# A change to a kernel

A Trainium2 kernel in Tile for eight cores. Each change is traced through the code before it is run; then its result is given, and at the end why.

## The inputs

From the reference program:

~~~python
D_MODEL = 1024
BATCH = 1
SEQ = 2048
DEPTH = 1
EPS = 1e-6
CONV_WIDTH = 4
MIX_WIDTH = 2 * D_MODEL
ATT_HEAD_DIM = 64
ATT_WIDTH = MIX_WIDTH // 4
ATT_HEADS = ATT_WIDTH // ATT_HEAD_DIM
Q_BLOCK = 128
SSD_HEAD_DIM = 64
SSD_WIDTH = MIX_WIDTH // 2
SSD_HEADS = SSD_WIDTH // SSD_HEAD_DIM
SSD_GROUPS = 2
SSD_STATE = 128
SSD_CHUNK = 128
SSD_CONV_DIM = SSD_WIDTH + 2 * SSD_GROUPS * SSD_STATE
DT_MIN = 0.001
DT_MAX = 0.1
LRU_WIDTH = MIX_WIDTH // 4
LRU_BLOCKS = 8
LRU_BLOCK_DIM = LRU_WIDTH // LRU_BLOCKS
LRU_C = 8.0
IN_SIZES = (ATT_WIDTH, ATT_WIDTH, ATT_WIDTH, ATT_WIDTH, ATT_HEADS,
            SSD_WIDTH, SSD_CONV_DIM, SSD_HEADS,
            LRU_WIDTH, LRU_WIDTH)
D_IN = sum(IN_SIZES)
kernel_name = 'hymba_fox_ssd_rglru_hybrid'
~~~

## The kernel

This version passes the check below. Parts that the changes do not touch are left out, as marked.

~~~python
import math
import concourse.bass as bass
from concourse import mybir
from concourse.libnrt import PhysicalAddress, get_dma_mask_from_physical, logical_to_physical_core_id
AF = mybir.ActivationFunctionType
ALU = mybir.AluOpType
AX = mybir.AxisListType
BF = mybir.dt.bfloat16
F32 = mybir.dt.float32
GROUPS = [list(range(8))]
NEG = -30000.0
PLACE = {0: (0, 0), 1: (1, 0), 2: (1, 1), 3: (0, 1)}
BLOCK = {v: k for k, v in PLACE.items()}
C_Q, C_K, C_V, C_ZA, C_F = 0, 512, 1024, 1536, 2048
C_ZS, C_XS, C_BC, C_DT, C_XL, C_ZL = 2056, 3080, 4104, 4616, 4632, 5144
def input_shard_spec():
    s = ("core_a", "core_b", "hbm")
    return {
# ... lines 19 to 25 left out
        "lru_b_a": (None, s),
        "lru_w_x": (None, s, None, None),
# ... lines 28 to 36 stand in the diff
        wk = es.enter_context(tc.sbuf_pool(name="wk", bufs=2))
        psG = es.enter_context(tc.psum_pool(name="psG", bufs=4))
# ... lines 39 to 42 left out
        def bcast(ap, shape):
            return ap.to_broadcast(shape)
        nosync = mybir.DependencyInfo(mybir.DependencyClass.NoSync, mybir.DependencyReason.DATA)
# ... lines 46 to 59 stand in the diff
        table_gate("natural_log_exp_and_others")
        pid = nc.sync.partition_id()
        x_sb = sb.tile([128, 2, 1024], BF, name="x_sb")
        for t in range(2):
            for ph in range(2):
                nc.sync.dma_start(
                    out=x_sb[ph * 64:(ph + 1) * 64, t, :],
                    in_=ins["x"][0][bass.ds(pid * 64 + BLOCK[t, ph] * 512, 64), :],
                )
        g_bc = sb.tile([128, 1024], BF, name="g_bc", tag="g_bc")
        nc.scalar.dma_start(out=g_bc[:], in_=ins["norm_g"][0:1, :].to_broadcast([128, 1024]))
        w_in = ins["w_in"][0].rearrange("(k p) c -> p k c", p=128)
        vlast = [None]
        def load_w(name, segs, width, after=None):
            w = sb.tile([128, 8, width], BF, name=name, tag=name)
            o = 0
            for base, n in segs:
                d = nc.sync.dma_start(out=w[:, :, o:o + n], in_=w_in[:, :, bass.ds(pid * n + base, n)])
                if after is not None:
                    tc.add_manual_dep(d.ins, after.ins.name, sync, reason="load order")
# ... lines 80 to 84 left out
        cwT = ins["ssd_conv_w"][0].rearrange("k c -> c k")
        cbT = ins["ssd_conv_b"][:, :].rearrange("o c -> c o")
# ... lines 87 to 91 left out
        WV = load_w("WV", [(C_V, 64), (C_F, 1), (C_DT, 2)], 67)
# ... lines 93 to 105 left out
        Wg = small("Wg", 128)
        dma(out=Wg[64:128, 0:64], in_=ins["lru_w_x"][0, 0])
        dma(out=Wg[64:128, 64:128], in_=ins["lru_w_a"][0, 0])
        bg = small("bg", 1)
        dma(out=bg[0:64, :], in_=col(ins["lru_b_x"]))
        dma(out=bg[64:128, :], in_=col(ins["lru_b_a"]))
# ... lines 112 to 116 left out
        for h in range(2):
            dma(out=dsk[h * 64:(h + 1) * 64, :], in_=ins["ssd_d"][:, h:h + 1].to_broadcast([64, 1]))
        ng = small("ng", 8)
        dma(out=ng[:], in_=ins["ssd_norm_g"][0].rearrange("(r p) -> p r", p=128))
        def tri(name, keep, fill, base_val, mult, step, op):
            t = sb.tile([128, 128], BF, name=name)
            nc.gpsimd.memset(t[:], keep)
            nc.gpsimd.affine_select(out=t[:], in_=t[:], compare_op=op, fill=fill, base=base_val,
                                    pattern=[[step, 128]], channel_multiplier=mult)
            return t
        ident = tri("ident", 1.0, 0.0, 0, 1, -1, ALU.is_equal)
        qa = sb.tile([128, 2048], BF, name="qa")
        ka = sb.tile([128, 2048], BF, name="ka")
        vo = sb.tile([128, 16, 128], BF, name="vo")
        raw2 = sb.tile([128, 4 + 2048], BF, name="raw2", tag="raw2")
        raw1 = sb.tile([128, 4 + 2048], BF, name="raw1", tag="raw1")
        cpad = sb.tile([128, 16, 70], BF, name="cpad")
        wpad = [sb.tile([128, 4, 70], BF, name=f"wpad{i}") for i in range(2)]
        ones = sb.tile([128, 128], BF, name="ones")
        on512 = sb.tile([128, 128], BF, name="on512")
# ... lines 137 to 143 stand in the diff
        ONE2 = 1.0019378662109375
        vm(ones[:].bitcast(F32), ONE2)
        vm(on512[:], 0.25 / 512)
        vm(qa[64:69, :].bitcast(F32), ONE2)
        vm(cpad[:].rearrange("p c j -> p (c j)").bitcast(F32), ONE2)
        for i in range(2):
            vm(wpad[i][:].rearrange("p c j -> p (c j)").bitcast(F32), ONE2)
        vm(vo[:].bitcast(F32)[:, :, 32:64], ONE2)
        vm(raw2[:, 0:4], 0.0)
        vm(raw1[:, 0:4], 0.0)
        vm(Wg[0:64, :], 0.0)
        vm(onesf[:], 1.0)
        vm(fp[:, 1, 0:1], 0.0)
        ss = sb.tile([128, 2], F32, name="ss")
        rs = sb.tile([128, 2], F32, name="rs")
# ... lines 159 to 185 stand in the diff
            incs = [cc.remote_dma_broadcast_einops(uu[p][:], xps[p][:], remote_sem=cc.sems[p],
                                                   repeat="R p k i -> S p k R i") for p in range(4)]
            for p in range(4):
                cc.wait_inc(cc.sems[p], incs[p], acquire=[uu[p][:]])
        uT = [t[:].rearrange("p k r i -> p k (r i)") for t in uu]
        R = slice(64, 128)
        tri_le = tri("tri_le", 1.0, 0.0, 0, -1, 1, ALU.is_ge)
        tri_gt = tri("tri_gt", 1.0, 0.0, 0, 1, -1, ALU.is_gt)
        maskS = tri("maskS", 0.0, NEG, 0, 1, -1, ALU.is_ge)
        maskT = tri("maskT", 0.0, NEG, 0, -1, 1, ALU.is_ge)
        qkgs = sb.tile([128, 1], F32, name="qkgs")
        pts = nc.gpsimd.tensor_scalar
        def pmul(o, i, c):
            pts(out=o, in0=i, scalar1=c, scalar2=1.0, op0=ALU.mult, op1=ALU.mult)
        pmul(qkgs[0:64, :], qkg[0:64, :], 0.125)
        pmul(qkgs[64:128, :], qkg[64:128, :], 1.0)
        cf2 = sb.tile([128, 5], F32, name="cf2")
        cf1 = sb.tile([128, 5], F32, name="cf1")
        nc.gpsimd.tensor_copy(out=cf2[:], in_=cw2[:])
        nc.gpsimd.tensor_copy(out=cf1[:], in_=cw1[:])
# ... lines 206 to 209 left out
        aexp = sb.tile([128, 2], F32, name="aexp")
        diagD = sb.tile([128, 128], BF, name="diagD")
        ngf = sb.tile([128, 8], F32, name="ngf")
        dskf = sb.tile([128, 1], F32, name="dskf")
        def late_params():
            act(t_ab[R, 0:1], lam[R, :], AF.Abs)
            act(t_ab[R, 1:2], t_ab[R, 0:1], AF.Exp, scale=-1.0)
            act(t_ab[R, 2:3], t_ab[R, 1:2], AF.Ln, bias=1.0)
            act(aexp[:], al[:], AF.Exp)
            pts(out=t_ab[R, 3:4], in0=lam[R, :], scalar1=-1.0, scalar2=0.0, op0=ALU.mult, op1=ALU.max)
            nc.gpsimd.tensor_tensor(out=t_ab[R, 3:4], in0=t_ab[R, 3:4], in1=t_ab[R, 2:3], op=ALU.add)
            pmul(sp4[R, 0:1], t_ab[R, 3:4], 4.0)
            pmul(sp4[R, 1:2], t_ab[R, 3:4], -4.0)
            pmul(aexp[:], aexp[:], -1.0)
        def later_params():
            for cd, cf in ((cd2, cf2),):
                for j in range(4):
                    pts(out=cd[:, j, :], in0=ident[:], scalar1=cf[:, j:j + 1], scalar2=1.0, op0=ALU.mult, op1=ALU.mult)
            pmul(bgh[:], bg[:], 0.5)
            pmul(dskf[:], dsk[:], 1.0)
            pmul(ngf[:], ng[:], 0.5)
            pts(out=diagD[:], in0=ident[:], scalar1=dskf[:], scalar2=1.0, op0=ALU.mult, op1=ALU.mult)
        post = [sb.tile([128, 1024], BF, name=f"post{h}") for h in range(2)]
        xsS = sb.tile([128, 2048], BF, name="xsS")
        szA = sb.tile([128, 2048], BF, name="szA")
        szS = sb.tile([128, 2048], BF, name="szS")
        z3 = sb.tile([128, 16, 3], F32, name="z3")
# ... lines 237 to 262 stand in the diff
        def qk_proj(b):
# ... lines 264 to 292 stand in the diff
            v_proj(b)
            qk_norm(b)
            if b == 1:
                W4 = load_w("W4", [(C_ZA, 64), (C_ZL, 64)], 128, after=vlast[0])
                W3 = load_w("W3", [(C_ZS, 128)], 128)
            if b == 2:
                late_params()
                rawproj(W2, raw2, 0)
# ... lines 301 to 315 stand in the diff
        nc.gpsimd.tensor_copy(out=adx[:], in_=adt[:].unsqueeze(3).to_broadcast([128, 16, 2, 64]))
        segs = []
        for b in range(4):
            seg = sb.tile([128, 4, 2, 128], BF, name="seg", tag="seg", bufs=2)
            nc.gpsimd.tensor_tensor(out=seg[:].rearrange("p c h s -> p (c h) s"),
                                    in0=tri_gt[:].unsqueeze(1).to_broadcast([128, 8, 128]),
                                    in1=adf[:, b * 8:(b + 1) * 8].unsqueeze(2).to_broadcast([128, 8, 128]),
# ... lines 323 to 408 stand in the diff
            sEb = sE[:, b * 4:(b + 1) * 4].rearrange("p c h s -> p (c h) s")
            nc.gpsimd.affine_select(out=sEb, in_=sEb, compare_op=ALU.is_ge, fill=0.0, base=0,
# ... lines 411 to 427 left out
        tr = [sb.tile([128, 1024], F32, name=f"tr{h}") for h in range(2)]
        th = [sb.tile([128, 1024], F32, name=f"th{h}") for h in range(2)]
        ixc = [sb.tile([128, 1024], BF, name=f"ixc{h}") for h in range(2)]
        pgrp = nc.sync.snap(pid // 4)
        BC = sb.tile([128, 2, 2048], BF, name="BC", tag="BC")
        BT, CT = BC[:, 0, :], BC[:, 1, :]
        def bc_proj(b):
            h, a = divmod(b, 2)
            cs = slice(a * 512, (a + 1) * 512)
# ... lines 437 to 443 stand in the diff
            with tc.collective(replica_groups=GROUPS, shared_outs=[e[:]], sems=4) as cc:
                for b in range(4):
# ... lines 446 to 449 left out
                    cs = slice(a * 512, (a + 1) * 512)
                    dst = e[h * 64:(h + 1) * 64, :, cs]
                    inc = cc.remote_dma_broadcast_einops(dst, post[h][0:64, cs], remote_sem=cc.sems[b],
                                                         repeat="R p f -> S p R f")
                    cc.wait_inc(cc.sems[b], inc, acquire=[dst])
            for h in range(2):
                hs = slice(h * 1024, (h + 1) * 1024)
                eh = e[h * 64:(h + 1) * 64]
                for j in range(2):
                    js = slice(j * 64, (j + 1) * 64)
                    nc.sync.dma_start(out=BT[js, hs], in_=eh[:, bass.ds(pgrp * 2 + j, 1), :])
                    bc_last[0] = nc.sync.dma_start(out=CT[js, hs], in_=eh[:, bass.ds(pgrp * 2 + 4 + j, 1), :])
        def lru_gates(b):
# ... lines 463 to 474 stand in the diff
            act(xsS[:, bs], xsS[:, bs], AF.Silu)
        def z_proj(W, dst, b):
# ... lines 477 to 483 stand in the diff
        xpad = [sb.tile([128, 4, 2, 128], BF, name=f"xpad{i}") for i in range(2)]
        for i in range(2):
            nc.gpsimd.memset(xpad[i][:], 0.0)
        mixS = [sb.tile([128, 8, 2, 64], BF, name=f"mixS{h}", tag=f"xp0{h}") for h in range(2)]
        mixA = [sb.tile([128, 8, 2, 64], BF, name=f"mixA{h}", tag=f"xp1{h}") for h in range(2)]
        recvS = [sb.tile([128, 8, 128], BF, name=f"recvS{h}", tag=("W2", "W1")[h]) for h in range(2)]
        recvA = [sb.tile([128, 8, 128], BF, name=f"recvA{h}", tag=("W4", "W3")[h]) for h in range(2)]
        ssd_t = {}
        def ssd_a(b):
            c4 = slice(b * 4, (b + 1) * 4)
# ... lines 494 to 519 stand in the diff
            h, a = PLACE[b]
            bs = slice(b * 512, (b + 1) * 512)
# ... lines 522 to 569 stand in the diff
            if b0 == 0:
                init = 0.0
# ... lines 572 to 578 stand in the diff
            w = slice(b * 512, (b + 1) * 512)
            l = slice(b % 2 * 512, (b % 2 + 1) * 512)
            eng.tensor_tensor(out=mixA[h][R, :, a, :], in0=th[b // 2][R, l].rearrange("p (s i) -> p s i", s=8),
                              in1=szA[R, w].rearrange("p (s i) -> p s i", s=8), op=ALU.mult)
        att_t = {}
        def att(b, k0=0, k1=None, pool=None):
            if k0 == 0:
                att_t[b] = psV.tile([128, 512], F32, name="pv") if pool is None else gps()
            pv = att_t[b]
            n = 4 * b + 4
            for kt in range(k0, n if k1 is None else k1):
# ... lines 590 to 620 stand in the diff
        def a2a(dst, src):
            with tc.collective(replica_groups=GROUPS, shared_outs=[dst[:]], sems=1) as cc:
                (recv,) = cc.sems
                inc = cc.remote_dma_broadcast_einops(dst[:], src[:].rearrange("p s a i -> p s (a i)"),
                                                     remote_sem=recv, rearrange="R p S f -> S p R f")
                cc.wait_inc(recv, inc, acquire=[dst[:]])
        wo = []
        w_out = ins["w_out"][0]
        def wdma(**kw):
            d = nc.sync.dma_start(**kw)
            tc.add_manual_dep(d.ins, bc_last[0].ins.name, nosync, reason="after the exchange")
        def load_wo():
            for i in range(4):
                w = sb.tile([128, 4, 1024], BF, name=f"wo{i}", tag="U", bufs=4)
# ... lines 635 to 640 left out
                                        in_=w_out[1536 + j * 256:1536 + (j + 1) * 256].rearrange("(r p) d -> p r d", p=64))
                wo.append(w)
# ... lines 643 to 660 stand in the diff
                r = arm.logical % 8
                phys = [logical_to_physical_core_id(arm.logical - r + i, arm.node_id_4) for i in range(8)]
                masks = [get_dma_mask_from_physical(p, phys[0]) for p in phys]
                if r:
                    d = PhysicalAddress.from_phys(phys[0], node_id=arm.node_id_4)
                    cc.remote_dma(dst[:, r, :], dst[:, 0, :], remote_sem=sem, pid=d.pnc, routing_id=d.rid,
                                  dma_engine_mask=masks[r])
                else:
                    cc.wait_entry_barrier(synchronizes=[dst[:, 1:8, :]])
                    cc.wait_inc(sem, sum(m.bit_count() for m in masks[1:]), acquire=[dst[:, 1:8, :]])
        def a2a_in(cc, sem, dst, src):
            inc = cc.remote_dma_broadcast_einops(dst[:], src[:].rearrange("p s a i -> p s (a i)"),
                                                 remote_sem=sem, rearrange="R p S f -> S p R f")
            cc.wait_inc(sem, inc, acquire=[dst[:]])
# ... lines 675 to 677 left out
        def outproj_s(h):
            for n in range(2):
# ... lines 680 to 694 stand in the diff
                og = ogs[h][n]
                gather(cc, cc.sems[2 + (1 - h) * 2 + n], og)
                with tc.If(pid == 0):
                    for a in range(2):
                        nc.sync.dma_start(out=out4[BLOCK[h, a], :, :, ns], in_=og[a * 64:(a + 1) * 64])
# ... lines 700 to 705 left out
        z_proj(W4, szA, 1)
# ... lines 707 to 718 left out
        z_proj(W4, szA, 2)
# ... lines 720 to 731 left out
        z_proj(W4, szA, 3)
        ssd_a(3)
        ssd_b(2)
        a2a(recvS[1], mixS[1])
        att_w(3)
        z_proj(W4, szA, 0)
# ... lines 738 to 748 left out
        og3 = sb.tile([128, 2, 8, 256], BF, name="og3", tag="BC")
# ... lines 750 to 758 stand in the diff
        lru_c(3, 1)
# ... lines 760 to 768 left out
        with tc.collective(replica_groups=GROUPS, shared_outs=[recvS[0][:], recvA[0][:]] +
                           [g[:, 1:8, :] for h in (1, 0) for g in ogs[h]], sems=7) as cc:
            a2a_in(cc, cc.sems[0], recvS[0], mixS[0])
            lru_mix(0, nc.gpsimd)
            lru_mix(3, nc.gpsimd)
# ... lines 774 to 779 left out
            a2a_in(cc, cc.sems[1], recvA[0], mixA[0])
            ssd_norm(0)
# ... lines 782 to 784 stand in the diff
~~~

## The check

Each version is built for the chip and then run in the instruction-level simulator with its race detector on. The run must end, and the outputs must be finite and agree with the reference within bounds. A version can fail by a data race, a semaphore race, a deadlock, NaN or inf, wrong values, a read of memory that it has not written, or a refusal by the build. The simulator fills memory that was never written with NaN and refuses most reads of bytes that still belong to an earlier tile. Tile gives a tile its slot at its first write; tiles of one tag take their slots in the order in which the code first writes them, while other ready work may be reordered; a deadlock over slots is found when the kernel is built.

## Change 1, to the kernel above

~~~diff
--- before.py
+++ after.py
@@ -28,9 +28,37 @@
         "lru_b_x": (None, s),
         "lru_lambda": (None, s),
     }
+ORDER_PE = """
+0+399 425 433 426+6 400+17 419 421 423 434+5 418 440+3 420 446 444 447 422 445 450 448 424 449 451+16 469+1
+472+1 475+1 478+3 468 482 471 474 477 483+17 502 504 506 508+17 501 526+13 503 540 505 541 507 542+12 556 558
+560 562+2 555 565 557 566 559 561 567+48 617+1 620+1 623+1 626 628 630 632 634 636 616 619 622 625 638 640
+642+20 664 666 668 670+1 673+1 676+9 687+1 690+7 627 698+3 629 702 631 703 633 704 635 705 637 639 706 641 707
+663 708 665 709+1 667 711 669 712 672 675 713 686 714+1 689 716+7 725+1 728+1 731+1 734+3 724 738+1 727 740
+730 733 741+40
+"""
+ORDER_DVE = """
+0 3+1 1+1 5+9 17 20 54 66 82 15+1 18+1 21+9 39 31+1 40+3 33 44 34 45 35 46+6 36+2 53 55+7 67+2 63 70 64+1 71+7
+83+1 79 85 80+1 86+12 100+3 99 104+1 113 109+1 106+2 111+1 114 118+5 115+2 124+5 131 130 132+5 141+9 138+2
+151+1 154 153 155+5 162 161 163 167+1 164+2 169+9 188+3 179 192+5 180 183 181 184 182 198 185+2 199 210 200+8
+211 209 212+12
+"""
+ORDER_ACT = """
+0 4 1 5 2 8 3 6+1 24 9+2 21 12 22+1 13+7 25+3 35 29 36+1 30+4 38+42 82 81 89 83 90 84 91 85+3 92+2 101 95+5
+102+2 106 105 107+17 152 165 125+4 131 130 132 134 133 135+1 138 137 139+12 153 155 154 156+7 166 164 167
+"""
+class _Log:
+    def __init__(self, engine):
+        self.engine, self.log = engine, []
+    def __getattr__(self, name):
+        f = getattr(self.engine, name)
+        def call(*a, **kw):
+            self.log.append(f(*a, **kw))
+            return self.log[-1]
+        return call
 def kernel(tc, ins, outs):
     nc = tc.nc
     out = outs[0][0]
+    PE_, DV_, AC_ = _Log(nc.tensor), _Log(nc.vector), _Log(nc.scalar)
     from contextlib import ExitStack
     with ExitStack() as es:
         sb = es.enter_context(tc.sbuf_pool(name="sb", bufs=1))
@@ -46,14 +74,14 @@
         sync = mybir.DependencyInfo(mybir.DependencyClass.Sync, mybir.DependencyReason.DATA)
         phase = {"gate": None, "ops": []}
         def act(out, in_, func, **kw):
-            i = nc.scalar.activation(out=out, in_=in_, func=func, **kw)
+            i = AC_.activation(out=out, in_=in_, func=func, **kw)
             if func in (AF.Exp, AF.Ln, AF.Silu, AF.Tanh):
                 if phase["gate"] is not None:
                     tc.add_manual_dep(i.ins, phase["gate"].ins.name, nosync, reason="table phase")
                 phase["ops"].append(i)
             return i
         def table_gate(func):
-            g = nc.scalar.preload_act_table_set(func)
+            g = AC_.preload_act_table_set(func)
             for o in phase["ops"]:
                 tc.add_manual_dep(g.ins, o.ins.name, nosync, reason="table phase")
             phase["gate"], phase["ops"] = g, []
@@ -137,7 +165,7 @@
         blk = sb.tile([128, 128], BF, name="blk")
         onesf = sb.tile([128, 16], F32, name="onesf")
         fp = sb.tile([128, 2, 16], F32, name="fp")
-        vm = nc.vector.memset
+        vm = DV_.memset
         vm(blk[:], 0.0)
         vm(blk[0:64, 0:64], 1.0 / 64)
         vm(blk[64:128, 64:128], 1.0 / 64)
@@ -159,27 +187,27 @@
         xps = {}
         for t in range(2):
             junk = wk.tile([128, 1024], BF, name="junk", tag="w2a")
-            nc.scalar.activation(out=junk[:], in_=x_sb[:, t, :], func=AF.Square, accum_out=ss[:, t:t + 1])
+            AC_.activation(out=junk[:], in_=x_sb[:, t, :], func=AF.Square, accum_out=ss[:, t:t + 1])
             act(rs[:, t:t + 1], ss[:, t:t + 1], AF.Ln, scale=1.0 / 1024, bias=1e-6)
             act(rs[:, t:t + 1], rs[:, t:t + 1], AF.Exp, scale=-0.5)
             u = wk.tile([128, 1024], BF, name="u", tag="w2b")
             pt = gps(BF)
             for hh in range(2):
                 sl = slice(hh * 512, (hh + 1) * 512)
-                st = nc.vector.scalar_tensor_tensor(out=u[:, sl], in0=x_sb[:, t, sl], scalar=rs[:, t:t + 1],
+                st = DV_.scalar_tensor_tensor(out=u[:, sl], in0=x_sb[:, t, sl], scalar=rs[:, t:t + 1],
                                                in1=g_bc[:, sl], op0=ALU.mult, op1=ALU.mult)
                 if t == 1 and hh == 0:
                     tc.add_manual_dep(st.ins, xcopy.ins.name, nosync, reason="first piece first")
                 for k in range(hh * 4, hh * 4 + 4):
-                    nc.tensor.transpose(out=pt[:, k * 128:(k + 1) * 128], in_=u[:, k * 128:(k + 1) * 128],
+                    PE_.transpose(out=pt[:, k * 128:(k + 1) * 128], in_=u[:, k * 128:(k + 1) * 128],
                                         identity=ident[:])
             for ph in range(2):
                 xp = sb.tile([128, 8, 64], BF, name=f"xp{t}{ph}", tag=f"xp{t}{ph}")
                 src = pt[:].rearrange("p (k a i) -> p k a i", k=8, a=2)[:, :, ph, :]
                 if ph == 0:
-                    xcopy = nc.vector.tensor_copy(out=xp[:], in_=src)
+                    xcopy = DV_.tensor_copy(out=xp[:], in_=src)
                 else:
-                    nc.scalar.copy(out=xp[:], in_=src)
+                    AC_.copy(out=xp[:], in_=src)
                 xps[BLOCK[t, ph]] = xp
         uu = [sb.tile([128, 8, 8, 64], BF, name=f"uT{p}", tag="U", bufs=4) for p in range(4)]
         with tc.collective(replica_groups=GROUPS, shared_outs=[t[:] for t in uu], sems=4) as cc:
@@ -237,26 +265,26 @@
         def proj(W, b):
             ps = gps()
             for k in range(8):
-                nc.tensor.matmul(ps[:], lhsT=W[:, k, :], rhs=uT[b][:, k, :], start=(k == 0), stop=(k == 7))
+                PE_.matmul(ps[:], lhsT=W[:, k, :], rhs=uT[b][:, k, :], start=(k == 0), stop=(k == 7))
             return ps
         def rawproj(W, raw, b):
             ps = proj(W, b)
-            nc.scalar.copy(out=raw[:, 4 + b * 512:4 + (b + 1) * 512], in_=ps[:])
+            AC_.copy(out=raw[:, 4 + b * 512:4 + (b + 1) * 512], in_=ps[:])
         def xs_conv(b):
             ps = proj(W1, b)
             c0 = 4 + b * 512
-            nc.scalar.copy(out=raw1[:, c0:c0 + 512], in_=ps[:])
+            AC_.copy(out=raw1[:, c0:c0 + 512], in_=ps[:])
             acc = wk.tile([128, 512], F32, name="acc", tag="w2a")
-            nc.scalar.activation(out=acc[:], in_=ps[:], func=AF.Identity, scale=cf1[:, 3:4], bias=cf1[:, 4:5])
+            AC_.activation(out=acc[:], in_=ps[:], func=AF.Identity, scale=cf1[:, 3:4], bias=cf1[:, 4:5])
             for j in (1, 2, 3):
-                nc.vector.scalar_tensor_tensor(out=(xsS[:, b * 512:(b + 1) * 512] if j == 3 else acc[:]),
+                DV_.scalar_tensor_tensor(out=(xsS[:, b * 512:(b + 1) * 512] if j == 3 else acc[:]),
                                                in0=raw1[:, c0 - j:c0 - j + 512], scalar=cf1[:, 3 - j:4 - j],
                                                in1=acc[:], op0=ALU.mult, op1=ALU.add)
         def conv(raw, cd, b):
             ps = gps()
             c0 = 4 + b * 512
             for j in range(4):
-                nc.tensor.matmul(ps[:], lhsT=cd[:, 3 - j, :], rhs=raw[:, c0 - j:c0 - j + 512], start=(j == 0),
+                PE_.matmul(ps[:], lhsT=cd[:, 3 - j, :], rhs=raw[:, c0 - j:c0 - j + 512], start=(j == 0),
                                  stop=(j == 3))
             return ps
         qk_t = {}
@@ -264,29 +292,29 @@
             ps = proj(W0, b)
             bs = slice(b * 512, (b + 1) * 512)
             sq = wk.tile([128, 512], BF, name="sq", tag="w1b")
-            nc.scalar.activation(out=sq[:], in_=ps[:], func=AF.Square)
+            AC_.activation(out=sq[:], in_=ps[:], func=AF.Square)
             qk_t[b] = ps, sq
         def qk_norm(b):
             ps, sq = qk_t[b]
             bs = slice(b * 512, (b + 1) * 512)
             p2 = gps()
-            nc.tensor.matmul(p2[:], lhsT=blk[:], rhs=sq[:], start=True, stop=True)
+            PE_.matmul(p2[:], lhsT=blk[:], rhs=sq[:], start=True, stop=True)
             rq = wk.tile([128, 512], F32, name="rq", tag="w2b")
             act(rq[:], p2[:], AF.Ln, bias=1e-6)
             act(rq[:], rq[:], AF.Exp, scale=-0.5)
-            nc.vector.scalar_tensor_tensor(out=qa[0:64, bs], in0=ps[0:64, :], scalar=qkgs[0:64, :], in1=rq[0:64, :],
+            DV_.scalar_tensor_tensor(out=qa[0:64, bs], in0=ps[0:64, :], scalar=qkgs[0:64, :], in1=rq[0:64, :],
                                            op0=ALU.mult, op1=ALU.mult)
-            nc.vector.scalar_tensor_tensor(out=ka[0:64, bs], in0=ps[R, :], scalar=qkgs[R, :], in1=rq[R, :],
+            DV_.scalar_tensor_tensor(out=ka[0:64, bs], in0=ps[R, :], scalar=qkgs[R, :], in1=rq[R, :],
                                            op0=ALU.mult, op1=ALU.mult)
         def v_proj(b):
             ps = gps()
             pv = ps[:, 0:268].rearrange("p (t c) -> p t c", t=4)
             for t in range(4):
                 for k in range(8):
-                    nc.tensor.matmul(pv[:, t, :], lhsT=uT[b][:, k, t * 128:(t + 1) * 128], rhs=WV[:, k, :],
+                    PE_.matmul(pv[:, t, :], lhsT=uT[b][:, k, t * 128:(t + 1) * 128], rhs=WV[:, k, :],
                                      start=(k == 0), stop=(k == 7))
-            vlast[0] = nc.scalar.copy(out=vo[:, b * 4:(b + 1) * 4, 0:64], in_=pv[:, :, 0:64])
-            nc.vector.tensor_tensor(out=z3[:, b * 4:(b + 1) * 4, :], in0=pv[:, :, 64:67],
+            vlast[0] = AC_.copy(out=vo[:, b * 4:(b + 1) * 4, 0:64], in_=pv[:, :, 0:64])
+            DV_.tensor_tensor(out=z3[:, b * 4:(b + 1) * 4, :], in0=pv[:, :, 64:67],
                                     in1=b3[:].unsqueeze(1).to_broadcast([128, 4, 3]), op=ALU.add)
         for b in range(4):
             qk_proj(b)
@@ -301,15 +329,15 @@
         xs_conv(0)
         rawproj(W2, raw2, 1)
         xs_conv(1)
-        nc.vector.tensor_scalar(out=z3[:, :, 0:1], in0=z3[:, :, 0:1], scalar1=-1.0, scalar2=None, op0=ALU.mult)
+        DV_.tensor_scalar(out=z3[:, :, 0:1], in0=z3[:, :, 0:1], scalar1=-1.0, scalar2=None, op0=ALU.mult)
         e3 = sb.tile([128, 16, 3], F32, name="e3")
         act(e3[:], z3[:], AF.Abs)
         act(e3[:], e3[:], AF.Exp, scale=-1.0)
         act(e3[:], e3[:], AF.Ln, bias=1.0)
         sp3 = sb.tile([128, 16, 3], F32, name="sp3")
-        nc.vector.scalar_tensor_tensor(out=sp3[:], in0=z3[:], scalar=0.0, in1=e3[:], op0=ALU.max, op1=ALU.add)
+        DV_.scalar_tensor_tensor(out=sp3[:], in0=z3[:], scalar=0.0, in1=e3[:], op0=ALU.max, op1=ALU.add)
         adt = sb.tile([128, 16, 2], BF, name="adt")
-        nc.vector.tensor_tensor(out=adt[:], in0=sp3[:, :, 1:3], in1=aexp[:].unsqueeze(1).to_broadcast([128, 16, 2]),
+        DV_.tensor_tensor(out=adt[:], in0=sp3[:, :, 1:3], in1=aexp[:].unsqueeze(1).to_broadcast([128, 16, 2]),
                                 op=ALU.mult)
         adf = adt[:].rearrange("p c h -> p (c h)")
         adx = sb.tile([128, 16, 2, 64], BF, name="adx")
@@ -323,86 +351,86 @@
                                     op=ALU.mult)
             segs.append(seg)
         def split(dst_hi, dst_lo, src, tmp):
-            nc.vector.tensor_copy(out=dst_hi, in_=src)
-            nc.vector.tensor_tensor(out=tmp, in0=src, in1=dst_hi, op=ALU.subtract)
-            nc.vector.tensor_copy(out=dst_lo, in_=tmp)
-        nc.vector.tensor_copy(out=fp[:, 0, :], in_=sp3[:, :, 0])
-        nc.vector.tensor_tensor_scan(out=fp[:, 1, 1:16], data0=onesf[:, 0:15], data1=fp[:, 0, 0:15], initial=0.0,
+            DV_.tensor_copy(out=dst_hi, in_=src)
+            DV_.tensor_tensor(out=tmp, in0=src, in1=dst_hi, op=ALU.subtract)
+            DV_.tensor_copy(out=dst_lo, in_=tmp)
+        DV_.tensor_copy(out=fp[:, 0, :], in_=sp3[:, :, 0])
+        DV_.tensor_tensor_scan(out=fp[:, 1, 1:16], data0=onesf[:, 0:15], data1=fp[:, 0, 0:15], initial=0.0,
                                      op0=ALU.mult, op1=ALU.add)
         fh = sb.tile([128, 2, 16], BF, name="fh")
         fl = sb.tile([128, 2, 16], BF, name="fl")
         ft = sb.tile([128, 2, 16], F32, name="ft")
         split(fh[:], fl[:], fp[:], ft[:])
         pc = psS.tile([128, 512], F32, name="s")
-        nc.tensor.matmul(pc[:, 0:16], lhsT=tri_le[:], rhs=fh[:, 0, :], start=True, stop=False)
-        nc.tensor.matmul(pc[:, 0:16], lhsT=tri_le[:], rhs=fl[:, 0, :], start=False, stop=False)
-        nc.tensor.matmul(pc[:, 0:16], lhsT=ones[:], rhs=fh[:, 1, :], start=False, stop=False)
-        nc.tensor.matmul(pc[:, 0:16], lhsT=ones[:], rhs=fl[:, 1, :], start=False, stop=True)
+        PE_.matmul(pc[:, 0:16], lhsT=tri_le[:], rhs=fh[:, 0, :], start=True, stop=False)
+        PE_.matmul(pc[:, 0:16], lhsT=tri_le[:], rhs=fl[:, 0, :], start=False, stop=False)
+        PE_.matmul(pc[:, 0:16], lhsT=ones[:], rhs=fh[:, 1, :], start=False, stop=False)
+        PE_.matmul(pc[:, 0:16], lhsT=ones[:], rhs=fl[:, 1, :], start=False, stop=True)
         c1 = sb.tile([128, 16], F32, name="c1")
         c2 = sb.tile([128, 16], F32, name="c2")
-        nc.vector.tensor_copy(out=c1[:], in_=pc[:, 0:16])
-        nc.vector.tensor_copy(out=cpad[:, :, 66], in_=c1[:])
-        nc.vector.tensor_tensor(out=c2[:], in0=c1[:], in1=cpad[:, :, 66], op=ALU.subtract)
-        nc.vector.tensor_copy(out=cpad[:, :, 67], in_=c2[:])
-        nc.vector.tensor_tensor(out=c1[:], in0=c2[:], in1=cpad[:, :, 67], op=ALU.subtract)
-        nc.vector.tensor_copy(out=cpad[:, :, 68], in_=c1[:])
+        DV_.tensor_copy(out=c1[:], in_=pc[:, 0:16])
+        DV_.tensor_copy(out=cpad[:, :, 66], in_=c1[:])
+        DV_.tensor_tensor(out=c2[:], in0=c1[:], in1=cpad[:, :, 66], op=ALU.subtract)
+        DV_.tensor_copy(out=cpad[:, :, 67], in_=c2[:])
+        DV_.tensor_tensor(out=c1[:], in0=c2[:], in1=cpad[:, :, 67], op=ALU.subtract)
+        DV_.tensor_copy(out=cpad[:, :, 68], in_=c1[:])
         for b in range(4):
             pr = psS.tile([128, 512], F32, name="s")
             for t in range(4):
-                nc.tensor.matmul(pr[0:69, t * 128:(t + 1) * 128], lhsT=cpad[:, b * 4 + t, 0:69], rhs=ident[:],
+                PE_.matmul(pr[0:69, t * 128:(t + 1) * 128], lhsT=cpad[:, b * 4 + t, 0:69], rhs=ident[:],
                                  start=True, stop=True)
-            nc.scalar.copy(out=ka[64:69, b * 512:(b + 1) * 512], in_=pr[64:69, :])
+            AC_.copy(out=ka[64:69, b * 512:(b + 1) * 512], in_=pr[64:69, :])
         pd = psS.tile([128, 512], F32, name="s")
-        nc.tensor.matmul(pd[:, 0:32], lhsT=tri_gt[:], rhs=adf, start=True, stop=True)
-        nc.tensor.matmul(pd[:, 32:64], lhsT=ones[:], rhs=adf, start=True, stop=True)
+        PE_.matmul(pd[:, 0:32], lhsT=tri_gt[:], rhs=adf, start=True, stop=True)
+        PE_.matmul(pd[:, 32:64], lhsT=ones[:], rhs=adf, start=True, stop=True)
         dec = sb.tile([128, 2, 16, 2], F32, name="dec")
         act(dec[:].rearrange("p a c h -> p (a c h)"), pd[:, 0:64], AF.Exp)
         dtd = sb.tile([128, 16, 2], F32, name="dtd")
-        nc.vector.tensor_tensor(out=dtd[:], in0=sp3[:, :, 1:3], in1=dec[:, 0], op=ALU.mult)
+        DV_.tensor_tensor(out=dtd[:], in0=sp3[:, :, 1:3], in1=dec[:, 0], op=ALU.mult)
         mxs = {}
         def att_max(b, ts):
             if b not in mxs:
                 mxs[b] = wk.tile([128, 4, 4], F32, name="mx"), wk.tile([128, 4], F32, name="nw")
                 if b < 3:
-                    nc.vector.memset(mxs[b][0][:], -3.0e38)
+                    DV_.memset(mxs[b][0][:], -3.0e38)
             mx, nw = mxs[b]
             for t in ts:
                 q0 = (b * 4 + t) * 128
                 for j in range(b + 1):
                     w = 512 if j < b else (t + 1) * 128
                     ps = psS.tile([128, 512], F32, name="s")
-                    nc.tensor.matmul(ps[:, 0:w], lhsT=qa[0:69, q0:q0 + 128], rhs=ka[0:69, j * 512:j * 512 + w],
+                    PE_.matmul(ps[:, 0:w], lhsT=qa[0:69, q0:q0 + 128], rhs=ka[0:69, j * 512:j * 512 + w],
                                      start=True, stop=(j < b), skip_group_check=True)
                     if j == b:
-                        nc.tensor.matmul(ps[:, w - 128:w], lhsT=ident[:], rhs=maskS[:], start=False, stop=True,
+                        PE_.matmul(ps[:, w - 128:w], lhsT=ident[:], rhs=maskS[:], start=False, stop=True,
                                          skip_group_check=True)
-                    nc.vector.tensor_reduce(out=mx[:, t, j:j + 1], in_=ps[:, 0:w], axis=AX.X, op=ALU.max)
+                    DV_.tensor_reduce(out=mx[:, t, j:j + 1], in_=ps[:, 0:w], axis=AX.X, op=ALU.max)
             if ts[-1] != 3:
                 return
-            nc.vector.tensor_reduce(out=nw[:], in_=mx[:], axis=AX.X, op=ALU.max, negate=True)
+            DV_.tensor_reduce(out=nw[:], in_=mx[:], axis=AX.X, op=ALU.max, negate=True)
             wp = wpad[b % 2]
-            nc.vector.tensor_scalar(out=nw[:], in0=nw[:], scalar1=2.0, scalar2=None, op0=ALU.add)
-            nc.vector.tensor_copy(out=wp[:, :, 64], in_=nw[:])
-            nc.vector.tensor_tensor(out=wp[:, :, 65], in0=nw[:], in1=wp[:, :, 64], op=ALU.subtract)
+            DV_.tensor_scalar(out=nw[:], in0=nw[:], scalar1=2.0, scalar2=None, op0=ALU.add)
+            DV_.tensor_copy(out=wp[:, :, 64], in_=nw[:])
+            DV_.tensor_tensor(out=wp[:, :, 65], in0=nw[:], in1=wp[:, :, 64], op=ALU.subtract)
         def att_w(b):
             wp = wpad[b % 2]
             pw = psS.tile([128, 512], F32, name="s")
             for t in range(4):
-                nc.tensor.matmul(pw[0:69, t * 128:(t + 1) * 128], lhsT=wp[:, t, 0:69], rhs=ident[:], start=True, stop=True)
-            nc.scalar.copy(out=qa[64:66, b * 512:(b + 1) * 512], in_=pw[64:66, :])
+                PE_.matmul(pw[0:69, t * 128:(t + 1) * 128], lhsT=wp[:, t, 0:69], rhs=ident[:], start=True, stop=True)
+            AC_.copy(out=qa[64:66, b * 512:(b + 1) * 512], in_=pw[64:66, :])
         E = sb.tile([128, 2048], BF, name="E")
         sE = sb.tile([128, 16, 2, 128], BF, name="sE", tag="sE")
         def decay(b):
             pe = gps()
             for c in range(4):
-                nc.tensor.matmul(pe[:, c * 128:(c + 1) * 128],
+                PE_.matmul(pe[:, c * 128:(c + 1) * 128],
                                  lhsT=adx[:, b * 4 + c].rearrange("p h e -> p (h e)"),
                                  rhs=tri_le[:], start=True, stop=True)
             act(E[:, b * 512:(b + 1) * 512], pe[:], AF.Exp)
             for i in range(2):
                 pg = gps()
                 for j in range(4):
-                    nc.tensor.matmul(pg[:, j * 128:(j + 1) * 128], lhsT=segs[b][:, i * 2 + j // 2, j % 2, :], rhs=tri_le[:],
+                    PE_.matmul(pg[:, j * 128:(j + 1) * 128], lhsT=segs[b][:, i * 2 + j // 2, j % 2, :], rhs=tri_le[:],
                                      start=True, stop=True)
                 cc0 = b * 4 + i * 2
                 act(sE[:, cc0:cc0 + 2].rearrange("p c h s -> p (c h s)"), pg[:], AF.Exp)
@@ -437,7 +465,7 @@
             bs = slice(b * 512, (b + 1) * 512)
             ps = conv(raw2, cd2, b)
             act(post[h][0:64, cs], ps[0:64, :], AF.Silu, bias=cf2[0:64, 4:5])
-            nc.scalar.activation(out=post[h][R, cs], in_=ps[R, :], func=AF.Identity, bias=cf2[R, 4:5])
+            AC_.activation(out=post[h][R, cs], in_=ps[R, :], func=AF.Identity, bias=cf2[R, 4:5])
         bc_last = [None]
         def bc_exchange():
             e = sb.tile([128, 8, 1024], BF, name="ev", tag="ev")
@@ -463,12 +491,12 @@
             h, a = divmod(b, 2)
             cs = slice(a * 512, (a + 1) * 512)
             gp = gps()
-            nc.tensor.matmul(gp[:], lhsT=Wg[:], rhs=post[h][:, cs], start=True, stop=True)
+            PE_.matmul(gp[:], lhsT=Wg[:], rhs=post[h][:, cs], start=True, stop=True)
             ti = wk.tile([128, 512], BF, name="ti", tag="w1b")
             act(ti[R, :], gp[0:64, :], AF.Tanh, scale=0.5, bias=bgh[0:64, :])
             act(tr[h][R, cs], gp[R, :], AF.Tanh, scale=0.5, bias=bgh[R, :])
             act(th[h][R, cs], tr[h][R, cs], AF.Tanh, scale=sp4[R, 0:1], bias=sp4[R, 0:1])
-            nc.vector.scalar_tensor_tensor(out=ixc[h][R, cs], in0=ti[R, :], scalar=1.0, in1=post[h][R, cs],
+            DV_.scalar_tensor_tensor(out=ixc[h][R, cs], in0=ti[R, :], scalar=1.0, in1=post[h][R, cs],
                                            op0=ALU.add, op1=ALU.mult)
         def xs_silu(b):
             bs = slice(b * 512, (b + 1) * 512)
@@ -477,7 +505,7 @@
             ps = proj(W, b)
             t = wk.tile([128, 512], BF, name="zt", tag="w1a")
             act(t[:], ps[:], AF.Tanh, scale=0.5)
-            nc.vector.scalar_tensor_tensor(out=dst[:, b * 512:(b + 1) * 512], in0=t[:], scalar=1.0, in1=ps[:],
+            DV_.scalar_tensor_tensor(out=dst[:, b * 512:(b + 1) * 512], in0=t[:], scalar=1.0, in1=ps[:],
                                            op0=ALU.add, op1=ALU.mult)
         Sall = sb.tile([128, 17, 128], BF, name="Sall", tag="raw1")
         nc.gpsimd.memset(Sall[:, 0, :], 0.0)
@@ -494,26 +522,26 @@
             pcb = psS.tile([128, 512], F32, name="s")
             for c in range(4):
                 cc_ = slice((b * 4 + c) * 128, (b * 4 + c + 1) * 128)
-                nc.tensor.matmul(pcb[:, c * 128:(c + 1) * 128], lhsT=BT[:, cc_], rhs=CT[:, cc_], start=True, stop=True)
+                PE_.matmul(pcb[:, c * 128:(c + 1) * 128], lhsT=BT[:, cc_], rhs=CT[:, cc_], start=True, stop=True)
             CB = wk.tile([128, 4, 128], BF, name="CB", tag="w1b")
-            nc.scalar.copy(out=CB[:], in_=pcb[:].rearrange("p (c l) -> p c l", c=4))
+            AC_.copy(out=CB[:], in_=pcb[:].rearrange("p (c l) -> p c l", c=4))
             M = wk.tile([128, 4, 2, 128], BF, name="M")
             for hh in range(2):
                 nc.gpsimd.tensor_tensor(out=M[:, :, hh, :], in0=sE[:, c4, hh, :], in1=CB[:], op=ALU.mult)
             ptx = psS.tile([128, 1024], BF, name="s")
             for c in range(4):
                 cc_ = slice((b * 4 + c) * 128, (b * 4 + c + 1) * 128)
-                nc.tensor.transpose(out=ptx[:, c * 128:(c + 1) * 128], in_=xsS[:, cc_], identity=ident[:])
-                nc.tensor.transpose(out=ptx[:, 512 + c * 128:512 + (c + 1) * 128], in_=BT[:, cc_], identity=ident[:])
+                PE_.transpose(out=ptx[:, c * 128:(c + 1) * 128], in_=xsS[:, cc_], identity=ident[:])
+                PE_.transpose(out=ptx[:, 512 + c * 128:512 + (c + 1) * 128], in_=BT[:, cc_], identity=ident[:])
             Bt = wk.tile([128, 4, 128], BF, name="Bt")
-            nc.scalar.copy(out=Bt[:].rearrange("p c n -> p (c n)"), in_=ptx[:, 512:1024])
+            AC_.copy(out=Bt[:].rearrange("p c n -> p (c n)"), in_=ptx[:, 512:1024])
             px = ptx[:, 0:512].rearrange("p (c h e) -> p c h e", c=4, h=2)
             xp_ = xpad[b % 2]
             for hh in range(2):
-                nc.vector.tensor_tensor(out=xp_[:, :, hh, hh * 64:(hh + 1) * 64], in0=px[:, :, hh, :],
+                DV_.tensor_tensor(out=xp_[:, :, hh, hh * 64:(hh + 1) * 64], in0=px[:, :, hh, :],
                                         in1=sp3[:, c4, 1 + hh].unsqueeze(2).to_broadcast([128, 4, 64]), op=ALU.mult)
             xd = wk.tile([128, 4, 2, 64], BF, name="xd")
-            nc.vector.tensor_tensor(out=xd[:], in0=px, in1=dtd[:, c4, :].unsqueeze(3).to_broadcast([128, 4, 2, 64]),
+            DV_.tensor_tensor(out=xd[:], in0=px, in1=dtd[:, c4, :].unsqueeze(3).to_broadcast([128, 4, 2, 64]),
                                     op=ALU.mult)
             ssd_t[b] = (M, Bt, xp_, xd)
         def ssd_b(b):
@@ -522,48 +550,48 @@
             M, Bt, xp_, xd = ssd_t[b]
             pst = gps()
             for c in range(4):
-                nc.tensor.matmul(pst[:, c * 128:(c + 1) * 128], lhsT=Bt[:, c, :],
+                PE_.matmul(pst[:, c * 128:(c + 1) * 128], lhsT=Bt[:, c, :],
                                  rhs=xd[:, c].rearrange("p h e -> p (h e)"), start=True, stop=True)
             for c in range(4):
                 cg = b * 4 + c
                 for hh in range(2):
                     e = slice(hh * 64, (hh + 1) * 64)
-                    nc.vector.scalar_tensor_tensor(out=Sall[:, cg + 1, e], in0=Sall[:, cg, e],
+                    DV_.scalar_tensor_tensor(out=Sall[:, cg + 1, e], in0=Sall[:, cg, e],
                                                    scalar=dec[:, 1, cg, hh:hh + 1],
                                                    in1=pst[:, c * 128 + hh * 64:c * 128 + (hh + 1) * 64],
                                                    op0=ALU.mult, op1=ALU.add)
             po = gps()
             for c in range(4):
                 cg = b * 4 + c
-                nc.tensor.matmul(po[:, c * 128:(c + 1) * 128], lhsT=Sall[:, cg, :], rhs=CT[:, cg * 128:(cg + 1) * 128],
+                PE_.matmul(po[:, c * 128:(c + 1) * 128], lhsT=Sall[:, cg, :], rhs=CT[:, cg * 128:(cg + 1) * 128],
                                  start=True, stop=True)
             t1 = wk.tile([128, 512], F32, name="t1")
-            nc.vector.tensor_tensor(out=t1[:], in0=po[:], in1=E[:, bs], op=ALU.mult)
+            DV_.tensor_tensor(out=t1[:], in0=po[:], in1=E[:, bs], op=ALU.mult)
             py = gps()
             for c in range(4):
                 cg = b * 4 + c
                 o = py[:, c * 128:(c + 1) * 128]
-                nc.tensor.matmul(o, lhsT=diagD[:], rhs=xsS[:, cg * 128:(cg + 1) * 128], start=True, stop=False)
+                PE_.matmul(o, lhsT=diagD[:], rhs=xsS[:, cg * 128:(cg + 1) * 128], start=True, stop=False)
                 for hh in range(2):
-                    nc.tensor.matmul(o, lhsT=xp_[:, c, hh, :], rhs=M[:, c, hh, :], start=False, stop=(hh == 1))
+                    PE_.matmul(o, lhsT=xp_[:, c, hh, :], rhs=M[:, c, hh, :], start=False, stop=(hh == 1))
             t2 = wk.tile([128, 512], BF, name="t2")
-            nc.vector.tensor_tensor(out=t2[:], in0=py[:], in1=t1[:], op=ALU.add)
-            nc.vector.tensor_tensor(out=mixS[h][:, :, a, :], in0=t2[:].rearrange("p (s i) -> p s i", s=8),
+            DV_.tensor_tensor(out=t2[:], in0=py[:], in1=t1[:], op=ALU.add)
+            DV_.tensor_tensor(out=mixS[h][:, :, a, :], in0=t2[:].rearrange("p (s i) -> p s i", s=8),
                                     in1=szS[:, bs].rearrange("p (s i) -> p s i", s=8), op=ALU.mult)
         def lru_a(h):
             av, m2 = tr[h], th[h]
             act(av[R, :], tr[h][R, :], AF.Exp, scale=sp4[R, 1:2], bias=sp4[R, 1:2])
             a2 = sb.tile([128, 1024], F32, name="a2", tag="raw2")
             nc.gpsimd.tensor_tensor(out=a2[R, :], in0=av[R, :], in1=av[R, :], op=ALU.mult)
-            nc.vector.scalar_tensor_tensor(out=m2[R, :], in0=a2[R, :], scalar=1.0, in1=m2[R, :],
+            DV_.scalar_tensor_tensor(out=m2[R, :], in0=a2[R, :], scalar=1.0, in1=m2[R, :],
                                            op0=ALU.add, op1=ALU.mult)
         def lru_b(h):
             m2 = th[h]
             act(m2[R, :], m2[R, :], AF.Ln, bias=1e-18)
             act(m2[R, :], m2[R, :], AF.Exp, scale=0.5, bias=-math.log(4.0))
             if h == 0:
-                nc.vector.memset(m2[R, 0:1], 0.25)
-            (nc.vector, nc.gpsimd)[h].tensor_tensor(out=m2[R, :], in0=m2[R, :], in1=ixc[h][R, :], op=ALU.mult)
+                DV_.memset(m2[R, 0:1], 0.25)
+            (DV_, nc.gpsimd)[h].tensor_tensor(out=m2[R, :], in0=m2[R, :], in1=ixc[h][R, :], op=ALU.mult)
         def lru_c(b0, n):
             g = b0 // 2
             l = slice(b0 * 512 - g * 1024, (b0 + n) * 512 - g * 1024)
@@ -572,7 +600,7 @@
             else:
                 p = b0 * 512 - 1
                 init = th[p // 1024][R, p % 1024:p % 1024 + 1]
-            nc.vector.tensor_tensor_scan(out=th[g][R, l], data0=tr[g][R, l], data1=th[g][R, l], initial=init,
+            DV_.tensor_tensor_scan(out=th[g][R, l], data0=tr[g][R, l], data1=th[g][R, l], initial=init,
                                          op0=ALU.mult, op1=ALU.add)
         def lru_mix(b, eng):
             h, a = PLACE[b]
@@ -590,31 +618,31 @@
                 q0 = max(0, kt - 4 * b) * 128
                 ps = psS.tile([128, 512], F32, name="s")
                 diag = kt >= 4 * b
-                nc.tensor.matmul(ps[:, q0:512], lhsT=ka[0:69, kt * 128:(kt + 1) * 128],
+                PE_.matmul(ps[:, q0:512], lhsT=ka[0:69, kt * 128:(kt + 1) * 128],
                                  rhs=qa[0:69, b * 512 + q0:(b + 1) * 512], start=True, stop=not diag,
                                  skip_group_check=True)
                 if diag:
-                    nc.tensor.matmul(ps[:, q0:q0 + 128], lhsT=ident[:], rhs=maskT[:], start=False, stop=True,
+                    PE_.matmul(ps[:, q0:q0 + 128], lhsT=ident[:], rhs=maskT[:], start=False, stop=True,
                                      skip_group_check=True)
                 P = wk.tile([128, 512], BF, name="P", bufs=3)
                 act(P[:, q0:512], ps[:, q0:512], AF.Exp)
-                nc.tensor.matmul(pv[:, q0:512], lhsT=vo[:, kt, :], rhs=P[:, q0:512], start=(kt == 0),
+                PE_.matmul(pv[:, q0:512], lhsT=vo[:, kt, :], rhs=P[:, q0:512], start=(kt == 0),
                                  stop=(kt == n - 1), skip_group_check=True)
         def att_out(b, rl, pz, p0, keep):
             pv = att_t[b]
             bs = slice(b * 512, (b + 1) * 512)
             ps_ = slice(p0, p0 + 64)
             if keep:
-                nc.scalar.copy(out=rl[ps_, :], in_=pv[64:128, :])
+                AC_.copy(out=rl[ps_, :], in_=pv[64:128, :])
             else:
                 act(rl[ps_, :], pv[64:128, :], AF.Ln)
-            nc.vector.tensor_tensor(out=pz[ps_, :], in0=pv[0:64, :], in1=szA[0:64, bs], op=ALU.mult)
+            DV_.tensor_tensor(out=pz[ps_, :], in0=pv[0:64, :], in1=szA[0:64, bs], op=ALU.mult)
         def att_tiles():
             return (wk.tile([128, 512], F32, name="rl"), wk.tile([128, 512], F32, name="pz", tag="w2a"))
         def att_mix(b, rl, pz, p0):
             h, a = PLACE[b]
             ps_ = slice(p0, p0 + 64)
-            nc.vector.tensor_tensor(out=mixA[h][0:64, :, a, :], in0=pz[ps_, :].rearrange("p (s i) -> p s i", s=8),
+            DV_.tensor_tensor(out=mixA[h][0:64, :, a, :], in0=pz[ps_, :].rearrange("p (s i) -> p s i", s=8),
                                     in1=rl[ps_, :].rearrange("p (s i) -> p s i", s=8), op=ALU.mult)
         def att_inv(rl, n):
             act(rl[0:n, :], rl[0:n, :], AF.Exp, scale=-1.0, bias=-math.log(2.0))
@@ -643,18 +671,18 @@
         xn = [sb.tile([128, 8, 128], BF, name=f"xn{h}", tag=("W0", "xn1")[h]) for h in range(2)]
         def ssd_norm(h):
             sq = wk.tile([128, 8, 128], BF, name="sq2", tag="M")
-            nc.scalar.activation(out=sq[:], in_=recvS[h][:], func=AF.Square)
+            AC_.activation(out=sq[:], in_=recvS[h][:], func=AF.Square)
             pn = psS.tile([128, 512], F32, name="s")
             for g in range(2):
                 for r in range(4):
-                    nc.tensor.matmul(pn[:, g * 128:(g + 1) * 128], lhsT=on512[:], rhs=sq[:, g * 4 + r, :],
+                    PE_.matmul(pn[:, g * 128:(g + 1) * 128], lhsT=on512[:], rhs=sq[:, g * 4 + r, :],
                                      start=(r == 0), stop=(r == 3))
             rn = wk.tile([128, 2, 128], F32, name="rn", tag="t1")
             rb = wk.tile([128, 2, 128], BF, name="rb")
             act(rn[:].rearrange("p g f -> p (g f)"), pn[:, 0:256], AF.Ln, bias=1e-6)
             act(rb[:], rn[:], AF.Exp, scale=-0.5)
             for r in range(8):
-                nc.vector.scalar_tensor_tensor(out=xn[h][:, r, :], in0=recvS[h][:, r, :], scalar=ngf[:, r:r + 1],
+                DV_.scalar_tensor_tensor(out=xn[h][:, r, :], in0=recvS[h][:, r, :], scalar=ngf[:, r:r + 1],
                                                in1=rb[:, r // 4], op0=ALU.mult, op1=ALU.mult)
         def gather(cc, sem, dst):
             for arm in tc.SwitchCoreId([mybir.EngineType.Pool]):
@@ -680,15 +708,15 @@
                 ns = slice(n * 512, (n + 1) * 512)
                 po = po_t[h, n] = gps()
                 for r in range(8):
-                    nc.tensor.matmul(po[:], lhsT=xn[h][:, r, :], rhs=wo[r // 4][:, r % 4, ns], start=(r == 0),
+                    PE_.matmul(po[:], lhsT=xn[h][:, r, :], rhs=wo[r // 4][:, r % 4, ns], start=(r == 0),
                                      stop=False, skip_group_check=True)
         def outproj_a(h):
             for n, (c0, w) in enumerate(PIECES[h]):
                 po = po_t[h, c0 // 512][:, c0 % 512:c0 % 512 + w]
                 for r in range(8):
-                    nc.tensor.matmul(po, lhsT=recvA[h][:, r, :], rhs=wo[2 + r // 4][:, r % 4, c0:c0 + w], start=False,
+                    PE_.matmul(po, lhsT=recvA[h][:, r, :], rhs=wo[2 + r // 4][:, r % 4, c0:c0 + w], start=False,
                                      stop=(r == 7), skip_group_check=True)
-                nc.vector.tensor_tensor(out=ogs[h][n][:, 0, :], in0=po, in1=x_sb[:, h, c0:c0 + w], op=ALU.add)
+                DV_.tensor_tensor(out=ogs[h][n][:, 0, :], in0=po, in1=x_sb[:, h, c0:c0 + w], op=ALU.add)
         def send(cc, h):
             for n, (c0, w) in enumerate(PIECES[h]):
                 ns = slice(c0, c0 + w)
@@ -750,9 +778,9 @@
         ogs = {1: [og01[:, 0], og01[:, 1]], 0: [og2[:], og3[:, 0], og3[:, 1]]}
         att_mix(2, rl12, pz12, 0)
         att_mix(1, rl12, pz12, 64)
-        lru_mix(1, nc.vector)
+        lru_mix(1, DV_)
         lru_c(2, 1)
-        lru_mix(2, nc.vector)
+        lru_mix(2, DV_)
         a2a(recvA[1], mixA[1])
         att(3, 0, 8)
         ssd_b(3)
@@ -782,3 +810,11 @@
             outproj_s(0)
             outproj_a(0)
             send(cc, 0)
+        for eng, text in ((PE_, ORDER_PE), (DV_, ORDER_DVE), (AC_, ORDER_ACT)):
+            for run in text.split("|"):
+                o = []
+                for tok in run.split():
+                    a, _, n = tok.partition("+")
+                    o += range(int(a), int(a) + int(n or 0) + 1)
+                for i, j in zip(o, o[1:]):
+                    tc.add_manual_dep(eng.log[j].ins, eng.log[i].ins.name, nosync, reason="issue order")
~~~

### Trace

1. Hunks in order.
   - ORDER_PE, ORDER_DVE and ORDER_ACT are new index strings; `_Log` wraps an engine and appends each result to a list.
   - `act`, `table_gate` and `vm` go through AC_ or DV_.
   - The prologue (u, pt, xp), the projections, the norms, the split/scan part, att_max, att_w and decay have `nc.tensor/vector/scalar` replaced by PE_/DV_/AC_. The same is done in bc_proj, lru_*, z_proj, ssd_*, att*, ssd_norm and outproj_*.
   - `(nc.vector, nc.gpsimd)[h]` and both `lru_mix(.., nc.vector)` calls take DV_.
   - The last hunk expands the strings and adds a nosync edge between each neighbouring pair.
   - No shape, tag, bank, semaphore or operand changes.

2. The wrapper. `f = getattr(self.engine, name)`, `self.log.append(f(*a, **kw))`, `return self.log[-1]`: arguments and result pass through unchanged. `vm = DV_.memset` binds one `call` closure, which logs on every use. `vlast[0] = AC_.copy(...)` still has `.ins`. `self.engine` and `self.log` are set in `__init__`, so `__getattr__` is not reached for them. Nothing wrong here.

3. Direction of the new edges. `tc.add_manual_dep(eng.log[j].ins, eng.log[i].ins.name, nosync, ...)` with `zip(o, o[1:])` gives i earlier and j later in the string. Existing use fixes the sense: `table_gate` calls `add_manual_dep(g.ins, o.ins.name, ...)` so that the gate follows the earlier phase ops. Hence log[j] comes after log[i]. There is no "|" in any string, so each engine gets one chain from its first token to its last.

4. The token `a+n` expands to `range(a, a+n+1)`. ORDER_DVE therefore begins 0, 3, 4, 1, 2, 5 to 14, 17, 20, 54, 66, 82, 15, 16, 18, 19, 21 to 30. Question: what are DVE 15, 16 and 17?

5. DVE counted by hand in trace order.
   - Memsets: blk three (0-2), ones 3, on512 4, qa 5, cpad 6, wpad 7-8, vo 9, raw2 10, raw1 11, Wg 12, onesf 13, fp 14.
   - Loop t=0: two `st = DV_.scalar_tensor_tensor(out=u[:, sl], ...)` are 15 and 16, and `xcopy = DV_.tensor_copy(out=xp[:], in_=src)` is 17.
   - Loop t=1: 18 and 19 are the st pair, 20 the copy.

6. Could left-out lines hold more logged DVE calls and shift these numbers? A cross-check further on:
   - the b loop adds one z3 op and two qk_norm ops per trip, 21-32;
   - two xs_conv calls, 33-38;
   - the z3 negation 39, sp3 40, adt 41, fp copy 42, scan 43, split 44-46;
   - the six c1/c2/cpad ops 47-52; dtd 53.
   
   Op 54 is then the first `DV_.memset(mxs[b][0][:], -3.0e38)` of att_max. The string lifts exactly 54 (and 66 and 82) to the front, as suits three input-free memsets for `b < 3`. The count is in step with the string, so no hidden call precedes it, and 17 is the t=0 xcopy.

7. What does 17 need? `src = pt[:].rearrange(...)[:, :, ph, :]` reads PSUM tile pt. pt is written by `PE_.transpose(out=pt[:, k * 128:(k + 1) * 128], in_=u[:, ...])`, k = 0..7 (PE 0-7). Those read u, which is written by DVE 15 (columns 0-511) and 16 (512-1023). So data order is 15, 16 → PE 0-7 → 17.

8. The chain says 14 → 17 → 20 → 54 → 66 → 82 → 15 → 16. So 15 must come after 17, and 17 after 15. That is a closed cycle: DVE 15 → PE transposes → DVE 17 → (order edges) → DVE 15. No slot or timing choice opens it: u and pt are the same tiles in that trip, and both relations are fixed. Op 20 is the same for t=1: it needs 18 and 19, which stand after it.

9. A possible escape: are nosync edges too weak to count? They add no semaphore, but they fix the order on the one engine, and the Trainium skill states that the VectorE queue is strict FIFO. With 17 ahead of 15 in that queue, 17 waits for transposes that wait for 15 behind it. Even if the builder let the edges through, the run would stop there.

10. ACT, same test. Index 0 is the gate (`g = AC_.preload_act_table_set(func)`), 1 Square, 2 Ln, 3 Exp, 4 `AC_.copy(out=xp[:], in_=src)` for t=0, then 5-8 for t=1. The following b loop puts late_params' Abs, Exp, Ln, Exp at 21-24 (9 + 3 trips of 4), and the string indeed lifts 24 and 21-23 early, so the numbering fits. ORDER_ACT begins 0, 4, 1, 5, 2, 8, 3: copy 4 precedes Square 1 and Exp 3. Copy 4 needs pt, which needs u, which needs `scalar=rs[:, t:t + 1]` from Exp 3. This is a second, independent cycle.

11. PE. 0+399 is trace order, so the prologue is untouched there. The tail counts back: outproj_a(0) with three pieces is 758-781, outproj_s(0) 742-757, ssd_norm(0) 734-741. ssd_b(3) takes 20 matmuls, and att(3, 0, 8) before it takes 16, which fits 626-641 with PV products on the odd numbers 627 to 641. Those, with 663, 665, 667, 669, 672, 675, 686 and 689, make sixteen, the k-tiles of att(3).

12. The string puts 627, the first PV product, after 697, with scores 626, 628, ... 688 ahead of it. Each exp writes `P = wk.tile([128, 512], BF, name="P", bufs=3)`. Three P tiles fill; the fourth exp waits for 627. The psS score tiles cannot be released without that exp, and eight banks with psG's four leave at most four for psS and psV together. PE would stall before 627. This rests on some left-out call lines, so it is secondary to steps 8 and 10.

13. Remaining places. The `(DV_, nc.gpsimd)[h].tensor_tensor` call and `lru_mix(.., DV_)` resolve through `__getattr__`. Operands are unchanged, so no new legality or space question arises. No semaphore wait is removed, so no new race arises from the edges.

14. Weighing. The DVE cycle 15 → transposes → 17 → 15 and the ACT cycle 3 → u → transposes → copy 4 → 1 → 3 are certain on every schedule and lie at the very start of the kernel; the P-slot stall comes later and is less firmly shown. The forecast is that the ordering edges contradict the data dependencies, and the build or the run ends in a deadlock before any value is produced.

Verdict before the run: it deadlocks (chance of passing: 4 in 100).

### Result

The version deadlocked.

~~~text
concourse.bass_interp.DeadlockException: Deadlock detected!
Tile Sall_859 (needed by I-860, InstMemset from kernel.py::511) is waiting for a slot of tag 'raw1' of pool 'sb' (bufs=1); all of that tag's slots are held by raw1_167.
If the tiles on a line above must be live at the same time, raise bufs= for their tag or give some of them another tag.
Core 0, ins I-194, InstActivation from kernel.py::55 deadlocked waiting for instruction I-212, InstTensorCopy from kernel.py::55 to start in instruction I-194
Core 0, ins I-195, InstActivation from kernel.py::55 deadlocked waiting for instruction I-194, InstActivation from kernel.py::55 to complete in instruction I-195
Core 0, ins I-201, InstMatmult from kernel.py::55 deadlocked waiting for instruction I-200, In
~~~

## Why change 1 failed

Another version passed the same check. Against the failing version:

~~~diff
--- before.py
+++ after.py
@@ -29,22 +29,32 @@
         "lru_lambda": (None, s),
     }
 ORDER_PE = """
-0+399 425 433 426+6 400+17 419 421 423 434+5 418 440+3 420 446 444 447 422 445 450 448 424 449 451+16 469+1
-472+1 475+1 478+3 468 482 471 474 477 483+17 502 504 506 508+17 501 526+13 503 540 505 541 507 542+12 556 558
-560 562+2 555 565 557 566 559 561 567+48 617+1 620+1 623+1 626 628 630 632 634 636 616 619 622 625 638 640
-642+20 664 666 668 670+1 673+1 676+9 687+1 690+7 627 698+3 629 702 631 703 633 704 635 705 637 639 706 641 707
-663 708 665 709+1 667 711 669 712 672 675 713 686 714+1 689 716+7 725+1 728+1 731+1 734+3 724 738+1 727 740
-730 733 741+40
+0+73 97 74+22 98+30 138+8 129+8 147+32 187 180+6 188+8 204+7 197+6 212+2 234+7 215 242+4 262+5 216 220 224
+217+2 225+1 221+1 227 223 276 268+1 228+3 277 247+1 232+1 254+1 278+3 249+4 256 258 260+1 257 259 282+2 292
+306 293+3 285+2 297+1 270+1 273 272 299 310+2 314+1 274+1 307 288+3 316 318 300 319 301+2 320 304+1 313 326
+308+1 317 321+4 327+3 334 338 331+1 342+3 333 339+2 335+2 354 346+2 355+2 362 350 358 366+3 363 359 364 370
+365 360+1 371 349 372+1 351 382 352+1 383+1 374 385+1 375+6 387+3 396+4 404+7 401+2 395 412 425+2 391+1 413
+393+1 428 414+2 429 417 430+3 418+1 421 423 446 450 447+2 454+11 478+1 420 434+1 451+1 436+1 480 453 481 422
+438 424 439+6 466+1 482+3 468 491 469+1 492+1 472+1 494 471 475 486+1 474 476 495+2 488 477 498 489+1 500 499
+502 520 504 521+2 506 501 508+3 503 512+5 549 505 507 518+1 524 528+1 540 525+2 550 530+2 541+7 562+4 551+1
+554 553 567+2 555+1 558 560 533+6 557 570+1 559 572+2 602+3 575+6 561 614+1 582+1 586 590 606+7 616+2 591
+620+1 623 592+2 624 595 584+1 619 596 622 597 625 598+3 587 626 628 588 630 589 642+4 650+11 647+1 632 627 629
+634 631 636 633 638 635 640 637 662 649 639 664 666 641 668 663 670+1 665 667 673+1 676+7 669 684+1 672 687+1
+722+1 675 725+1 686 728+1 689+1 731+1 691 698 692+3 699 724 727 730 696+1 733 706+3 734+7 710+3 700+5 714+7
+742+5 750+2 748+1 753+1 758+7 755+2 766+15
 """
 ORDER_DVE = """
-0 3+1 1+1 5+9 17 20 54 66 82 15+1 18+1 21+9 39 31+1 40+3 33 44 34 45 35 46+6 36+2 53 55+7 67+2 63 70 64+1 71+7
-83+1 79 85 80+1 86+12 100+3 99 104+1 113 109+1 106+2 111+1 114 118+5 115+2 124+5 131 130 132+5 141+9 138+2
-151+1 154 153 155+5 162 161 163 167+1 164+2 169+9 188+3 179 192+5 180 183 181 184 182 198 185+2 199 210 200+8
-211 209 212+12
+14 10 13 12 4 9 11 3 5 0 6 2 8 54 66 1 7 15+1 19 17+1 20+3 25+1 24 28+1 27 30 39 31+1 40 42 41 43+2 33 46 34+3
+47 38 48+4 55 63 53 64 58 65 57 56 59 82 60+1 67 62 68+6 83 75+3 84+1 79 86 80 89 87+1 81 90+4 100+3 95+4
+106+1 109 108 110 105 112 111 104 113+1 118+10 115+2 130+5 129 136 141+6 154 137 148+1 155 152 138+2 153 156+5
+163 162 150+1 164+2 178 167+8 179 176 188 177 189+1 180 191 181 183+1 182 192 185 193+2 186 196 187 197 199
+198 200+2 204 203 205 207+1 206 209 212+1 218+2 217 210 221 214+2 211 222+2
 """
 ORDER_ACT = """
-0 4 1 5 2 8 3 6+1 24 9+2 21 12 22+1 13+7 25+3 35 29 36+1 30+4 38+42 82 81 89 83 90 84 91 85+3 92+2 101 95+5
-102+2 106 105 107+17 152 165 125+4 131 130 132 134 133 135+1 138 137 139+12 153 155 154 156+7 166 164 167
+0+3 5+2 4 24 8 21+2 9+4 15+1 14 17 19+1 25 18 26 28 27 29 35+2 30+1 33+1 32 43+2 38 40 39 47+1 41+1 49 46 50+1
+53 52 55+1 54 57+1 62 61 59+1 63 74 73 72 75 70 64 71 65+3 76+1 69 82 84 79 83 80+1 78 85 89+2 86 92 87+1 101
+94+1 93 100 96+3 102 106+3 103+1 110 105 112+1 111 114+3 121 118+2 122 124 123 126 125 127+2 131 130 132 134
+133 135+1 138+2 137 141+2 152 144+7 153 155 154 156 159+2 157+1 162 165 163+1 166+1
 """
 class _Log:
     def __init__(self, engine):
~~~

The new edges force each engine's listed order: `tc.add_manual_dep(eng.log[j].ins, eng.log[i].ins.name, nosync, ...)` over `zip(o, o[1:])`. That rule comes from the code.

ORDER_ACT begins `0 4 1 5 2 8 3`. ACT 0 is the gate, 1 Square, 2 Ln, 3 Exp, and 4 `AC_.copy(out=xp[:], in_=src)` for t=0. The copy must precede Square, yet it reads pt, which is transposed from u, which needs rs from Exp 3, which needs Square. Likely this is the printed pair: I-194 (Square) waits for I-212, an InstTensorCopy, to start, and I-195 (Ln) waits for I-194. Counting one id per tile, as Sall_859 and I-860 suggest, puts that copy at I-212.

ORDER_DVE has a second cycle: `17 20 54 66 82 15+1` puts the xcopy 17 before the writes 15 and 16 of u that feed it.

The `raw1` line is likely a symptom: raw1's users never get ordered, so Sall cannot take its slot.

In the repair, `0+3 5+2 4` in ORDER_ACT and `15+1 19 17+1 20+3` in ORDER_DVE put each copy after its producers. This cures both cycles.

On a chip. The build stops while the instructions are being ordered, so no program exists and nothing reaches a chip.

The trace in hindsight. The forecast was right. Steps 8 and 10 decided it; the message shows the edge of step 10, likely as I-194 and I-212. 

The recount agrees: DVE 15 to 20 cover the two prologue trips, 21-32 and 33-38 the next groups, and ACT 21-24 late_params.

The sites of 66 and 82 in step 6 and the call order in steps 11 and 12 rest partly on left-out lines. The P stall of step 12 was not reached by the message. The passing version lacks it: only scores 626, 628, 630 and 632 precede 627 there, against scores for all sixteen k-tiles here. It also lacks the DVE cycle. The doubt in step 9 is settled: nosync edges did count while instructions were being ordered.

To carry over. When a change adds a hand-written issue order, number the logged calls of each engine in trace order and check that every entry stands after the producers it needs, following the chain through the other engines; start with the entries moved forward.
